# A change to a kernel

A Trainium2 kernel in Tile. Each change is traced through the code before it is run; then its result is given, and at the end why.

## The inputs

From the reference program:

~~~python
D_MODEL = 1024
BATCH = 1
SEQ = 256
DEPTH = 2
CHUNK = 64
HEAD_DIM = 128
MIX_WIDTH = D_MODEL
RET_WIDTH = MIX_WIDTH // 2
SB_WIDTH = MIX_WIDTH - RET_WIDTH
N_RET_HEADS = RET_WIDTH // HEAD_DIM
N_SB_HEADS = SB_WIDTH // HEAD_DIM
D_FF = ((8 * D_MODEL // 3 + 255) // 256) * 256
SB_BLOCK = 128
ROPE_BASE = 10000.0
EPS = 1e-6
IN_WIDTHS = (RET_WIDTH, RET_WIDTH, RET_WIDTH, RET_WIDTH, SB_WIDTH, SB_WIDTH, SB_WIDTH)
IN_WIDTH = sum(IN_WIDTHS)
IN_SPLITS = tuple(int(c) for c in np.cumsum(IN_WIDTHS)[:-1])
GRID_W = 64
CTX_LEN = 256
N_MOD = 9
D_FF_2 = int(math.ceil(8 * D_MODEL / 3 / 128)) * 128
FFN_RES = 0.5
NEG_INF = -1e30
A_WIDTH = D_MODEL // 4
A_HEADS = 4
A_HEAD_DIM = A_WIDTH // A_HEADS
CHUNK_2 = 128
B_WIDTH = D_MODEL // 2
B_HEADS = 4
B_V_DIM = B_WIDTH // B_HEADS
B_QK_DIM = B_V_DIM // 2
C_WIDTH = D_MODEL // 4
C_HEAD_DIM = 64
C_HEADS = C_WIDTH // C_HEAD_DIM
C_KV_HEADS = 2
C_GROUP = C_HEADS // C_KV_HEADS
WINDOW = 128
BLK = 128
W_UV_A = 2 * A_WIDTH
def setup_inputs(seed=0):
    out = dict(first_inputs(seed))
    for name, value in second_inputs(seed + 1).items():
        if name != "x":
            out[name + "_2"] = value
    return out
def setup_inputs(seed=0):
    import zlib
    import numpy as np
    out = dict(_drawn_inputs(seed))
    spreads = {}
    factors = {'ret_norm_g': 5.776,
     'sb_norm_g': 3.325,
     'norm2_g': 3.087,
     'final_g': 2.813,
     'norm_pre_2': 4.546,
     'norm_post_2': 5.186,
     'gmlp_v_gain_2': 25.357,
     'gmlp_b_s_2': 73.425,
     'diff_subln_2': 200.0,
     'swa_sink_2': 8.0}
    for name, (base, spread) in spreads.items():
        noise = np.random.default_rng([zlib.crc32(name.encode()), seed]).standard_normal(out[name].shape)
        drawn = base * np.exp(spread * noise) if base else spread * noise
        out[name] = __import__('jax').numpy.asarray(drawn.astype(out[name].dtype))
    for name, factor in factors.items():
        out[name] = (out[name] * factor).astype(out[name].dtype)
    return out
~~~

## The kernel

This version passes the check below. Parts that the changes do not touch are left out, as marked.

~~~python
import math
import inspect
from contextlib import ExitStack
import numpy as np
import concourse.bass as bass
import concourse.tile as tile
from concourse import mybir
from concourse._compat import with_exitstack
F32 = mybir.dt.float32
F32R = mybir.dt.float32r
I32 = mybir.dt.int32
AF = mybir.ActivationFunctionType
# ... lines 13 to 15 left out
P = 128
D = 1024
S = 256
KT = D // P
DEPTH = 2
DFF = 2816
NJ = DFF // P
EPS = 1e-6
# ... lines 24 to 26 left out
GW = 1024
R_SLOTS = 5
RAW_SLOTS = 4
# ... lines 30 to 35 stand in the diff
MP0 = 2
CLS_H = 0.5
CLS_T = 0.5
# ... lines 39 to 47 left out
PR_H = 0
# ... lines 49 to 51 left out
L_TR = -3500.0
# ... lines 53 to 125 left out
CLASS = {"part": 3, "head": CLS_H, "tr": CLS_T, "post": CLS_P, "row_last": CLS_R, "row_add": CLS_A, "rfac": CLS_F,
# ... lines 127 to 129 left out
class Meter:
    def __init__(self):
        self.free = {"v": 0.0, "a": 0.0, "pe": 0.0}
        self.at, self.last = 0.0, None
        self.act_set = None
        self.spawned = []
    def op(self, e, ns):
        at = self.at if e == self.last else self.at + LATENCY[self.last]
        self.at = self.free[e] = max(at, self.free[e]) + ns
        self.last = e
# ... lines 140 to 145 stand in the diff
        n = 1
        for d in args[1 if op == "tensor_reduce" else 0].shape[1:]:
            n *= d
        aps = sum(1 for a in list(args[2:]) + [kw.get(x) for x in ("bias", "scale", "accum_out")]
                  if a is not None and hasattr(a, "shape"))
# ... lines 151 to 156 left out
        if self.name == "a":
            if op == "activation" and args[2].name in ACT_SET and ACT_SET[args[2].name] != self.meter.act_set:
                self.meter.act_set = ACT_SET[args[2].name]
                self.meter.op("a", 1283.0)
# ... lines 161 to 166 left out
    def __getattr__(self, op):
        f = getattr(self.eng, op)
        if op == "dma_start":
            return f
        def go(*args, **kw):
# ... lines 172 to 177 stand in the diff
        self.pe = PE_NS.get(kind, 0)
        self.banks = BANKS.get(kind, 1) if self.pe else 0
        self.start = self.done = None
        self.cls = CLASS.get(kind, 1)
        self.first = False
        self.keep = 0
        self.frees = 0
        self.live = 0
        self.end = 0.0
class Tail:
    def __init__(self, gen, unit, at, last, n):
        self.gen, self.unit, self.at, self.last, self.n = gen, unit, at, last, n
        self.after(next(gen))
# ... lines 191 to 196 stand in the diff
        super().__init__()
        self.name, self.prio = name, prio
    def add(self, kind, fn, grans=(), deps=()):
        u = Unit(kind, fn, tuple(grans), tuple(deps), self)
        for g in u.grans:
            g.left += 1
        self.append(u)
        return u
def run(streams, grans, r_slots, raw_slots, load, split, meter):
    for i, g in enumerate(grans):
# ... lines 207 to 210 left out
    free = meter.free
# ... lines 212 to 223 left out
        at = 0.0
# ... lines 225 to 229 left out
    def runway():
        w = 0.0
        seen = set()
        for s in streams:
            for u in s[pos[s]:pos[s] + 24]:
# ... lines 235 to 238 left out
                if any(d.start is None and d not in seen for d, _ in u.deps):
# ... lines 240 to 243 left out
    def finish(u):
        nonlocal banks
        u.done = u.end
        banks += u.banks - u.keep + u.frees
        if u.first:
            for _ in range(raw_slots):
                issue(0.0)
    def add_tail(gen, u, at, last):
        nonlocal n_tail
        n_tail += 1
        tails.append(Tail(gen, u, at, last, n_tail))
        if u is not None:
            u.live += 1
    def take_spawned(u):
        todo, meter.spawned = meter.spawned, []
# ... lines 259 to 265 stand in the diff
        take_spawned(u)
        if nxt is not None:
            x.after(nxt)
            return
        tails.remove(x)
        if u is None:
            if x.n_piece % 2 == 1:
                ready_at.append(x.at + LATENCY[x.last])
# ... lines 274 to 278 left out
        if u.live == 0:
            finish(u)
    while True:
        best = None
        jobs = []
        for s in streams:
# ... lines 285 to 305 left out
            if best is None or (at, s.prio) < best[:2]:
                best = (at, s.prio, u)
        i, p = divmod(piece, 2)
        cls_w = 2
        at_w = None
        if i < len(grans) and i < len(raw_at) and (i < r_slots or grans[i - r_slots].free is not None):
            at_w = raw_at[i] if i < r_slots else max(raw_at[i], grans[i - r_slots].free)
        if at_w is not None or any(x.unit is None for x in tails):
            n = len(ready_at)
            left = 4 - (piece - 2 * n)
            if t + runway() - (max(free["v"], free["a"]) + left * SPLIT) < SLACK:
                cls_w = CLS_W
        if at_w is not None:
# ... lines 319 to 329 stand in the diff
            return
        if best is not None and (job is None or best[0] <= job[0]):
            at, _, u = best
# ... lines 333 to 337 left out
            meter.at, meter.last, free["pe"] = at, None, at
            f = u.fn()
            t = free["pe"] + 35.0
            if at < cold:
                t += min(t - at, (cold - at) / 2)
            meter.at = max(meter.at, t)
            for g in u.grans:
                g.start = at
                g.left -= 1
                if g.left == 0:
                    g.free = t
# ... lines 349 to 355 left out
        b, cls, at, u, x = job
# ... lines 357 to 377 left out
def tile_two_blocks(ctx: ExitStack, tc, io, out):
    nc = tc.nc
    meter = Meter()
    V, A = Engine(nc.vector, "v", meter), Engine(nc.scalar, "a", meter)
# ... lines 382 to 385 left out
    hl_p = ctx.enter_context(tc.tile_pool(name="hl_p", bufs=R_SLOTS))
    wk = ctx.enter_context(tc.tile_pool(name="wk", bufs=1))
    sm = ctx.enter_context(tc.tile_pool(name="sm", bufs=4))
    ps_mm = ctx.enter_context(tc.tile_pool(name="ps_mm", bufs=8, space=PSUM))
# ... lines 390 to 392 left out
    dr = ctx.enter_context(tc.tile_pool(name="dr", bufs=1, space=bass.MemoryType.DRAM))
    res = [wk.tile([P, 2, D], F32, name=f"res{c}") for c in range(2)]
    X, H = 0, 1
    vecs = cpool.tile([P, 306], F32, name="vecs")
    V_N1, V_N2, V_RET, V_SB, V_SUB = 0, 16, 32, 40, 48
    V_C, V_PRE, V_POST, V_BM = 50, 66, 114, 162
    sc = cpool.tile([P, 2, KT], F32, name="sc")
    modt = [cpool.tile([P, 2, 72], F32, name=f"modt{l}") for l in range(DEPTH)]
    gain = [[cpool.tile([P, 3, KT], F32, name=f"gain{l}{c}") for c in range(2)] for l in range(DEPTH)]
    coefd = [dr.tile([48, P], F32, name=f"coefd{l}") for l in range(DEPTH)]
    lamt = cpool.tile([P, DEPTH], F32, name="lamt")
    sinkt = cpool.tile([P, DEPTH, 4], F32, name="sinkt")
    subg = cpool.tile([P, DEPTH], F32, name="subg")
# ... lines 406 to 412 stand in the diff
        return wk.tile(shape, F32, tag="t2k", name=name, bufs=4)
    def t1k(shape, name):
        return wk.tile(shape, F32, tag="t1k", name=name, bufs=3)
# ... lines 416 to 425 left out
    def mm3(ps, lh, ll, rh, rl, first, last):
        PE.matmul(ps, lh, rh, start=first, stop=False)
        PE.matmul(ps, lh, rl, start=False, stop=False)
        PE.matmul(ps, ll, rh, start=False, stop=last)
    def proj(ps, gs, y):
        for k in range(KT):
            for m, g in enumerate(gs):
                mm3(ps[:, m, :], wsl(g, 0, k, 0, P), wsl(g, 1, k, 0, P), y[:, 0, k, :], y[:, 1, k, :],
                    k == 0 and m == 0, k == KT - 1 and m == 1)
    def proj_t(ps, gp, y):
        for b in range(2):
            for k in range(KT):
                g = gp[k // 4]
                mm3(ps[:, b, :], y[:, 0, k, b * P:(b + 1) * P], y[:, 1, k, b * P:(b + 1) * P],
# ... lines 440 to 453 stand in the diff
                V.scalar_tensor_tensor(y, a, 1.5, y, op0=ALU.add, op1=ALU.mult)
        return y
# ... lines 456 to 476 stand in the diff
    def tail_of(*stages):
        def gen():
            for eng, fn in stages:
# ... lines 480 to 500 stand in the diff
                    ytile[c] = wk.tile([P, 2, KT, S], F32R, tag=f"y{c}", name=f"y{c}")
                y, z = ytile[c], box["z"]
                ps = mm_ps([P, 2, S], "mm_y")
                for j in range(2):
                    k = 2 * i + j
                    for b in range(2):
                        PE.transpose(ps[:, j, b * P:(b + 1) * P], z[:, b, k * P:(k + 1) * P], ident)
                def tail():
                    ks = [(2 * i + j, ps[:, j, :]) for j in range(2)]
                    yield A
                    for k, q in ks:
                        if shift_of is None:
                            A.activation(y[:, 0, k, :], q, AF.Copy, scale=gain_of(k))
                        else:
                            A.activation(y[:, 0, k, :], q, AF.Identity, bias=shift_of(k), scale=gain_of(k))
                    yield V
                    if shift_of is None:
                        for k, q in ks:
                            V.scalar_tensor_tensor(y[:, 1, k, :], q, gain_of(k), y[:, 0, k, :],
                                                   op0=ALU.mult, op1=ALU.subtract)
                        return
                    t = [t1k([P, S], "t") for _ in range(2)]
                    for (k, q), t_ in zip(ks, t):
                        V.scalar_tensor_tensor(t_, q, gain_of(k), y[:, 0, k, :], op0=ALU.mult, op1=ALU.subtract)
                    for (k, q), t_ in zip(ks, t):
# ... lines 526 to 532 stand in the diff
        return u
    def pre_raw(gain_of, deps_lo, deps_hi, keep):
        box = {}
        def tr(i):
            def fn():
                if i == 0:
                    ytile[X] = wk.tile([P, 2, KT, S], F32R, tag="y0", name="y0")
                y = ytile[X]
                ps = mm_ps([P, 2, S], "mm_y")
                for j in range(2):
                    for b in range(2):
                        PE.transpose(ps[:, j, b * P:(b + 1) * P], res[X][:, b, (2 * i + j) * P:(2 * i + j + 1) * P],
                                     ident)
                def tail():
                    ks = [(2 * i + j, ps[:, j, :]) for j in range(2)]
                    yield A
                    for k, q in ks:
                        A.activation(y[:, 0, k, :], q, AF.Copy, scale=gain_of(k))
                    yield V
                    for k, q in ks:
                        V.scalar_tensor_tensor(y[:, 1, k, :], q, gain_of(k), y[:, 0, k, :],
                                               op0=ALU.mult, op1=ALU.subtract)
                return tail
            return fn
# ... lines 557 to 563 stand in the diff
            bcast(ps, box["r"])
            def tail():
                yield A
                w = wk.tile([P, 3, S], F32, tag=keep, name="rfac")
                box["rb"], box["cos"], box["sin"] = w[:, 0], w[:, 1], w[:, 2]
                A.copy(w[:, 0], ps[:, :S])
                yield V
                if keep == "B0":
                    V.tensor_mul(w[:, 1:3], T1["rope1"].rearrange("p (c n) -> p c n", c=2),
                                 w[:, 0:1].to_broadcast([P, 2, S]))
# ... lines 574 to 604 stand in the diff
                    if mode == "sb":
                        t = wk.tile([P, 2, D], F32, tag=f"A{c}", name=f"fo{c}")
                        fo[c] = [[t[:, x, y * 512:(y + 1) * 512] for y in range(2)] for x in range(2)]
                    else:
                        fo[c] = [[None, None], [None, None]]
                if mode == "sb":
                    ps = mm_ps([P, 512], "mm_r")
                else:
                    if first:
                        fo[c][b][e] = mm_ps([P, 512], "mm_f")
                    ps = fo[c][b][e]
                op, cl = (True, True) if mode == "sb" else (first, last)
                for k in range(2):
                    xh, xl = (t[:, b * P:(b + 1) * P] for t in src_of(k))
                    mm3(ps, xh, xl, wsl(gp[e], 0, k, 0, 512), wsl(gp[e], 1, k, 0, 512),
                        op and k == 0, cl and k == 1)
                def tail():
                    if mode == "sb":
                        if first:
                            yield A
                            A.copy(fo[c][b][e], ps)
                        else:
                            yield V
                            V.tensor_add(fo[c][b][e], fo[c][b][e], ps)
# ... lines 629 to 641 stand in the diff
            u.banks = int(first or mode == "sb")
            u.keep = int(first and mode != "sb")
            u.frees = int(last and mode == "res")
# ... lines 645 to 651 stand in the diff
            def fn():
                y = ytile[c]
                ps = mm_ps([P, 2, S], "mm_c")
                proj(ps, (gg[j], gu[j]), y)
                def tail():
                    if fac is None:
                        yield A
                        sg = t1k([P, S], "sg")
                        A.activation(sg, ps[:, 0, :], AF.Silu)
                        yield V
                        V.tensor_mul(sg, sg, ps[:, 1, :])
                    else:
                        yield V, fac["u"]
                        gu_ = t2k([P, 2, S], "gu")
                        sg = gu_[:, 0]
                        V.tensor_mul(gu_, ps, fac["rb"].unsqueeze(1).to_broadcast([P, 2, S]))
                        yield A
                        A.activation(sg, sg, AF.Silu)
                        yield V
                        V.tensor_mul(sg, sg, gu_[:, 1])
                    yield A
                    if j == 0:
                        abox["t"] = wk.tile([P, 4, 2, S], F32R, tag=f"B{c}", name=f"a{c}")
                    hl = abox["t"][:, j % 4]
                    A.copy(hl[:, 0, :], sg)
                    yield V
                    V.tensor_sub(hl[:, 1, :], sg, hl[:, 0, :])
                    abox[j] = hl
                return tail
            cols[j] = st.add("col", fn, grans=[gg[j], gu[j]], deps=dep if j == 0 else ())
            pace.append(cols[j])
        def row(s):
            def src(k):
# ... lines 685 to 691 stand in the diff
                row(j // 2 - 1)
        return row(NJ // 2 - 1)
    def load_m(ap, n):
# ... lines 695 to 698 left out
    def load_rows(ap, n):
        return [[Gran(ap[i * GC:(i + 1) * GC, 512 * e:512 * (e + 1)].rearrange("(k p) n -> p k n", p=P), "row")
                 for e in range(2)] for i in range(n)]
# ... lines 702 to 704 left out
    sx = Stream("x", 2)
    sh = Stream("h", PR_H)
# ... lines 707 to 711 left out
    pace0, pace1 = [], []
# ... lines 713 to 748 left out
        ps = at_ps([P, 512], "at_v")
# ... lines 750 to 752 left out
        ps = at_ps([P, 512], "at_v")
        n = [(16, 50), (66, 96), (162, 72), (234, 72)]
        for r, (at, m) in zip(tok["rows"], n):
# ... lines 756 to 762 left out
        V.tensor_reduce(sl, pr, axis=AX.X, op=ALU.add)
# ... lines 764 to 771 left out
    u.first = True
    u_s1 = sx.add("start1", start1)
    u_s2 = sat.add("start2", start2, deps=[(u_s1, 25000.0)])
    mod_done = {}
    totals = {}
    def mod_units(l, lo, hi, pace, after, buffers):
# ... lines 778 to 786 left out
            def fn():
                if g == g0 and c == 0:
                    M["raw"], M["acc"] = buffers()
                    for n in range(len(M["raw"])):
                        load(g + n)
                r = M["raw"][g % len(M["raw"])]
                if k == 0:
                    V.tensor_scalar_mul(M["acc"][i % 2][c], r, sc[:, c, k:k + 1])
                else:
                    V.scalar_tensor_tensor(M["acc"][i % 2][c], r, sc[:, c, k:k + 1], M["acc"][i % 2][c],
                                           op0=ALU.mult, op1=ALU.add)
                if c == 1:
                    load(g + len(M["raw"]))
            return fn
        def total(i, c, e):
            def fn():
                ps = mm_ps([P, 4, P], "mm_t")
                m = modt[l][:, c, 8 * i + 4 * e:8 * i + 4 * e + 4]
                for j in range(4):
                    PE.transpose(ps[:, j, :], M["acc"][i % 2][c][:, (4 * e + j) * P:(4 * e + j + 1) * P], ident)
                def tail():
                    yield V
                    V.tensor_reduce(m, ps, axis=AX.X, op=ALU.add)
                    at = V_BM + 72 * l + 8 * i + 4 * e
                    V.tensor_add(m, m, vecs[:, at:at + 4])
                return tail
            return fn
        def fin(j):
            cf = sm.tile([P, 2, KT], F32, tag="cf", name="cf", bufs=1)
            pre = vecs[:, V_PRE + (l * 3 + j) * 8:V_PRE + (l * 3 + j) * 8 + 8]
            post = vecs[:, V_POST + (l * 3 + j) * 8:V_POST + (l * 3 + j) * 8 + 8]
# ... lines 818 to 836 left out
        for g in range(g0, g1):
            i, k = divmod(g, 8)
            dep = ([(u_part, MGAP)] if g > g0 else [(pace, 0.0)]) + after
# ... lines 840 to 850 left out
    def mgain(l, c, j):
        return lambda k: gain[l][c][:, j, k:k + 1]
    def mshift(l, c, j):
        return lambda k: modt[l][:, c, 24 * j + k:24 * j + k + 1]
# ... lines 855 to 860 left out
    def block1_layer(l, dep):
        gw = load_mix(io["w_in"][l], IN1 // GC, (4, 5, 12, 13))
        B = {}
# ... lines 864 to 873 left out
        u, fac = pre_raw(lambda k: vecs[:, V_N1 + 8 * l + k:V_N1 + 8 * l + k + 1], *dep, "B0")
        first = [(u, L_TR)]
        ev = {}
        def rope(name, gi):
            def fn():
                ps = mm_ps([P, 2, S], "mm_c")
                proj(ps, gw[gi], ytile[X])
                def tail():
                    yield V, fac["u"]
                    hb = gi % 2
                    dst = B[name][:, 2 * hb:2 * hb + 2, :]
                    t2 = t2k([P, 2, S], "rt")
                    cos = fac["cos"].unsqueeze(1).to_broadcast([P, 2, S])
                    V.tensor_mul(dst, ps, cos)
                    for a, b in ((0, 64), (64, 0)):
                        sn = fac["sin"][b:b + 64].unsqueeze(1).to_broadcast([64, 2, S])
                        V.tensor_mul(t2[a:a + 64], ps[b:b + 64], sn)
                    V.tensor_add(dst, dst, t2)
                return tail
            return fn
        def plain(name, gi, scale):
            def fn():
                if gi == 10:
                    alloc1()
                ps = mm_ps([P, 2, S], "mm_c")
                proj(ps, gw[gi], ytile[X])
                def tail():
                    yield V, fac["u"]
                    hb = gi % 2
                    dst = B[name][:, 2 * hb:2 * hb + 2, :]
                    rb = fac["rb"].unsqueeze(1).to_broadcast([P, 2, S])
                    if scale != 1.0:
                        V.scalar_tensor_tensor(dst, ps, scale, rb, op0=ALU.mult, op1=ALU.mult)
                    else:
                        V.tensor_mul(dst, ps, rb)
                    if name == "rg":
                        yield A
                        A.activation(dst, dst, AF.Silu)
                return tail
            return fn
        def tokm(name, gi):
            def fn():
                ps = mm_ps([P, 2, GC], "mm_c")
                proj_t(ps, gw[gi], ytile[X])
                def tail():
                    yield A, fac["u"]
                    hb = gi % 2
                    for b in range(2):
                        A.mul(B[name][:, b, hb * GC:(hb + 1) * GC], ps[:, b, :], fac["r"][:, b:b + 1])
                return tail
            return fn
        order = [(plain("sk", 10, 1.0), 10, "sk0"), (plain("sq", 8, 128 ** -0.5), 8, "sq0"),
# ... lines 926 to 930 left out
        for fn, gi, nm in order:
            ev[nm] = sx.add("rope1" if nm[:2] in ("rk", "rq") else "proj", fn, grans=gw[gi], deps=first)
            first = ()
# ... lines 934 to 940 left out
        for h in range(4):
# ... lines 942 to 959 left out
            def r3(h=h):
                ps = at_ps([P, 512], "at_m")
                PE.matmul(ps[:, :S], T1["sb1"][:, C_ONED:C_ONED + P], B["ro"][:, h, :], start=True, stop=True)
                def tail():
# ... lines 964 to 966 left out
                    A.activation(B["rq2"][:, h, :], B["ro"][:, h, :], AF.Square)
                return tail
            ret.append((r1, r2, r3))
        def head_stats(src, name):
            def f():
                ps = st_ps("st_h")
                for h in range(4):
                    for b in range(2):
                        PE.matmul(ps[:, 2 * h + b:2 * h + b + 1], B[src][:, h, b * P:(b + 1) * P], onec[:, 0:1],
# ... lines 976 to 982 stand in the diff
        for h in range(4):
            def s1(h=h):
                ps = at_ps([P, 512], "at_z")
                scores(ps, B["sk"], B["sq"], h)
                def tail():
                    yield A
                    if h % 2 == 0:
                        B["zz"] = wk.tile([P, 2, 384], F32, tag="p", name="z", bufs=3)
                    z = B["zz"][:, h % 2, :]
                    e = t2k([P, 384], "e")
                    A.copy(z, ps[:, :384])
                    A.activation(e, ps[:, :384], AF.Abs)
                    A.activation(e, e, AF.Exp, scale=-1.0)
                    A.activation(e, e, AF.Ln, bias=1.0)
                    yield V
                    sp = t2k([P, 384], "sp")
# ... lines 999 to 1072 left out
        def sdep(part, h):
            i = h // 2
            return [[(ev[f"sk{i}"], 0.0), (ev[f"sq{i}"], 0.0)], [], [(ev[f"sv{i}"], 0.0)]][part]
# ... lines 1076 to 1079 left out
        us = sat.add("hstat", head_stats("sq2", "srs"), deps=[(u, 0.0)])
        usa = sat.add("happly", sapply, deps=[(us, 0.0)])
# ... lines 1082 to 1084 left out
        go = load_rows(io["w_out"][l], 4)
        for n_, i in enumerate((2, 3, 0, 1)):
            dep = [(ura, 0.0)] if i == 0 else ([(usa, 0.0)] if i == 2 else ())
# ... lines 1088 to 1094 stand in the diff
                ctab[X] = wk.tile([P, D], F32, tag="coef0", name="fing")
# ... lines 1096 to 1116 stand in the diff
        return [t[:, x, :] for t in r for x in range(2)], [[a[:, x, 0, :], a[:, x, 1, :]] for x in range(2)]
    def mod_buf2():
        r = wk.tile([P, 2, D], F32, tag="k2", name="modraw")
        r2 = [wk.tile([P, D], F32, tag="p", name="modraw", bufs=3) for _ in range(2)]
        a = wk.tile([P, 2, D], F32, tag="v2", name="modacc")
        a2 = [wk.tile([P, D], F32, tag="wt", name="modacc", bufs=2) for _ in range(2)]
        return [r[:, 0, :], r[:, 1, :]] + r2, [[a[:, 0, :], a[:, 1, :]], a2]
    mod_units(0, 0, 2, pace0[1], [(u_s2, 0.0)], mod_buf1)
    urk.deps += ((totals[0, 1], 0.0),)
    mod_units(0, 2, 4, pace0[23], [(u_s2, 0.0)], mod_buf1)
# ... lines 1127 to 1129 left out
    def open2():
        for b in range(2):
            for e in range(2):
                sq_piece(H, b, e, rpiece(H, b, e))
        C2["t"] = wk.tile([P, N_C2], F32, tag="c2", name="tab_c2")
        G.dma_start(C2["t"], io["tab_c2"])
    u_open = sh.add("start1", open2, deps=[(usa1, 0.0), (mod_done[0, 0], 0.0), (totals[0, 3], 0.0)])
    u_open.pe = u_open.banks = 0
    ORDER = [5, 6, 7, 8, 9, 2, 3, 4, 1, 0]
    def attn2(l, c, main, gw, kv_only, dep, kvdeps):
        B = {}
# ... lines 1141 to 1166 left out
        def step(name, fn, g, deps=(), after=None):
# ... lines 1168 to 1184 left out
        def roped(name, gi, dst_of, scale, nop, deps=()):
            box = {}
            def fn():
                if name == "kb0":
                    alloc()
                ps = colps(gi)
                def tail():
                    yield A
                    t = dst_of() if c == H else t2k([P, 2, S], "kr")
                    if scale == 1.0:
                        A.copy(t, ps)
                    else:
                        A.mul(t, ps, scale)
                    box["t"] = t
                return tail
# ... lines 1200 to 1203 left out
            def fn():
                ps = mm_ps([P, 2, GC], "mm_c")
                proj_t(ps, gw[7 + i], ytile[c])
                def tail():
                    yield A
                    A.copy(K2["v"][:, n0:n0 + 2, i * GC:(i + 1) * GC], ps)
                return tail
            step(f"vb{i}", fn, gw[7 + i])
        def kcvc():
            box = {}
            def fn():
                ps = colps(9)
                def tail():
                    yield A
                    t = t2k([P, 2, S], "kcr")
                    A.copy(t, ps)
                    box["t"] = t
                return tail
            def after():
# ... lines 1223 to 1227 left out
                def tail():
                    yield A
                    A.copy(K2["vc"][:, n0:n0 + 2, :].rearrange("p b n -> p (b n)"), ps[:, :S])
                    if c == X:
                        yield from rot()
# ... lines 1233 to 1237 left out
        def uvv():
            def fn():
                ps = mm_ps([P, 2, GC], "mm_c")
                proj_t(ps, gw[1], ytile[c])
                def tail():
                    yield A
                    vf = B["gv"]
                    A.activation(vf, ps, AF.Gelu_apprx_tanh)
                    yield V
                    v = vf.rearrange("p b n -> p (b n)").rearrange("p (a d) -> p a d", d=64)
                    q = t2k([P, 8, 64], "t2")
# ... lines 1249 to 1255 stand in the diff
                    V.tensor_mul(vf, vf, K2["vg"].unsqueeze(1).to_broadcast([P, 2, GC]))
                return tail
            step("v", fn, gw[1])
        def uvu():
            def fn():
                ps = colps(0)
                return tail_of((A, lambda: A.activation(B["gu"], ps, AF.Gelu_apprx_tanh)))
            step("u", fn, gw[0])
        roped("kb0", 5, lambda: K2["k"][:, 0:2, half], 1.0, 1, [dep] + ([(totals[l, 8], 0.0)] if c == H else kvdeps[:1]))
# ... lines 1265 to 1271 left out
        if c == H or l == DEPTH - 1:
            def layer_consts():
                ws = t2k([P, 4, P], "wsr")
                nc.sync.dma_start(ws, io["gmlp_w_s_2"][l].rearrange("h p q -> p h q"))
# ... lines 1276 to 1297 left out
        def ptile():
            return wk.tile([P, 2, 512], F32, tag="p", name="p", bufs=3)
        def small():
            return sm.tile([P, 8], F32, tag="sx", name="sx", bufs=5)
# ... lines 1302 to 1323 left out
        for h in range(4):
            for b in range(2):
# ... lines 1326 to 1349 left out
                def avf(h=h):
# ... lines 1351 to 1354 left out
                    def tail():
# ... lines 1356 to 1358 left out
                        A.activation(B["bq"], ps[:, :S], AF.Square)
                    return tail
                def bst(h=h):
                    if h == 0:
                        B["brv"] = sm.tile([P, 8], F32, tag=f"brv{c}", name="brv", bufs=1)
                    ps = st_ps("st_h")
                    for e in range(2):
                        PE.matmul(ps[:, e:e + 1], B["bq"][:, e * P:(e + 1) * P], onec[:, 0:1], start=True, stop=True)
                    def tail():
# ... lines 1368 to 1374 stand in the diff
                              (avf, [(ev["vb0"], 0.0), (ev["vb1"], 0.0)], bst) if b == 1 else None))
        for v in range(2):
            for g in range(2):
                for b in range(2):
                    hh = v * 2 + g
                    def sc(v=v, g=g, b=b, hh=hh):
# ... lines 1381 to 1383 left out
                        def tail():
# ... lines 1385 to 1390 left out
                            yield from soft([(p, ps, x)], sinkt[:, l, hh:hh + 1])
# ... lines 1392 to 1424 left out
                    V.tensor_add(t[:, i], ps[:, i], K2["bs"][:, i, :].unsqueeze(1).to_broadcast([P, 2, P]))
                tf = t.rearrange("p i b n -> p i (b n)")
                V.tensor_mul(tf, tf, B["gu"])
# ... lines 1428 to 1450 left out
        post = []
        last = ub = None
        for i in range(len(items)):
# ... lines 1454 to 1457 left out
            todo, post = post, []
# ... lines 1459 to 1476 left out
        while post:
            todo, post = post, []
# ... lines 1479 to 1481 left out
    def own_end(f, nc_, nr):
        gg, gu, gd = f
        own = []
        def new(g):
            own.append(Gran(g.ap, g.kind))
            return own[-1]
        r = [list(gg), list(gu), [list(q) for q in gd]]
        for j in range(NJ):
            if j >= NJ - nc_:
                r[0][j], r[1][j] = new(gg[j]), new(gu[j])
            for s in ([j // 2 - 1] if j >= 3 and j % 2 == 1 else []) + ([NJ // 2 - 1] if j == NJ - 1 else []):
                if s >= NJ // 2 - nr:
                    r[2][s] = [new(g) for g in gd[s]]
        gd[-1][1].then = own
        return r
    def own_start(fh, fx, n):
        own = []
        for j in range(n):
            for i in range(2):
                fx[i][j] = Gran(fh[i][j].ap, "m")
# ... lines 1502 to 1508 stand in the diff
        f0 = (load_m(io["ffn_w_gate_2"][l, 0], NJ), load_m(io["ffn_w_up_2"][l, 0], NJ),
              load_rows(io["ffn_w_down_2"][l, 0], 11))
        gw = load_mix(io["w_in_2"][l], 10, (1, 7, 8))
        qcw = io["w_in_2"][l][:, 4 * GC:5 * GC].rearrange("(k p) (v g d) -> p k v g d", p=P, v=2, g=2)
        gw[4] = [Gran([qcw[:, :, v, g, :] for v in range(2)], "m") for g in range(2)]
        go = [load_rows(io["w_out_2"][l], 4) for _ in range(2)]
        f1 = (load_m(io["ffn_w_gate_2"][l, 1], NJ), load_m(io["ffn_w_up_2"][l, 1], NJ),
              load_rows(io["ffn_w_down_2"][l, 1], 11))
        ff = {H: (f0, f1), X: (own_end(f0, OWN_C, OWN_R), f1 if last else own_end(f1, OWN_C, OWN_R))}
        go_x = [g for i in (1, 2, 0, 3) for g in go[X][i]]
        if last:
            pass
        else:
            (f1[1][OWN_A - 1] if OWN_A else go[H][3][1]).then += go_x
            own_start(f1, ff[X][1], OWN_A + OWN_B)
# ... lines 1524 to 1536 stand in the diff
            od, ev = attn2(l, c, main, gw, last and c == H, (u, L_TR), kvdeps)
            if c == H:
# ... lines 1539 to 1541 left out
            for n_, i in enumerate((1, 2, 0, 3)):
                def src(k, i=i, c=c):
                    o = otile[c]
# ... lines 1545 to 1565 stand in the diff
                    if g.idx is None:
                        g.idx = len(seen)
                        seen.append(g)
    def load(i):
# ... lines 1570 to 1572 left out
        if isinstance(g.ap, list):
            for e, ap in enumerate(g.ap):
# ... lines 1575 to 1595 left out
def kernel(**inputs):
# ... lines 1597 to 1602 left out
    arrays, io = {}, {}
    tabs = const_tables()
    for name in _INS + list(tabs):
        a = tabs[name] if name in tabs else _np.ascontiguousarray(inputs[name])
        arrays[f"in_{name}_dram"] = a
        io[name] = nc.dram_tensor(f"in_{name}_dram", a.shape, _mybir.dt.from_np(a.dtype), kind="ExternalInput").ap()
# ... lines 1609 to 1613 left out
~~~

## The check

Each version is built for the chip and then run in the instruction-level simulator with its race detector on. The run must end, and the outputs must be finite and agree with the reference within bounds. A version can fail by a data race, a semaphore race, a deadlock, NaN or inf, wrong values, a read of memory that it has not written, or a refusal by the build. The simulator fills memory that was never written with NaN and refuses most reads of bytes that still belong to an earlier tile. Tile gives a tile its slot at its first write; tiles of one tag take their slots in the order in which the code first writes them, while other ready work may be reordered; a deadlock over slots is found when the kernel is built. The race detector takes semaphore waits and drains, with what follows from them, as order. Queue order serves between TensorE's matmuls and transposes, except in the row-tile case below; on another engine it does not order a compute instruction's write after an earlier compute instruction's read, whatever the distance. It also counts as data races, when nothing orders them, two engines on one PSUM bank and 32-partition quadrant, reads included; two matmuls from different row tiles of one tiling mode into one bank and quadrant; and two Pool instructions in which different Q7 cores both read or both write the same 16 partitions, the cores being counted from each operand's start partition. A wait on an engine's compute instruction covers its earlier compute instructions. Most reads of SBUF or PSUM bytes last written under another tensor's name are refused, padding included.

## Change 1, to the kernel above

~~~diff
--- before.py
+++ after.py
@@ -30,6 +30,8 @@
 SLACK = 2500.0
 SPLIT = 620.0
 CLS_W = 0
+CHAIN = 130.0
+BONUS = 150.0
 DIST = 2
 XMODE = "ps"
 MGAP = 0.0
@@ -140,6 +142,7 @@
     def spawn(self, gen):
         self.spawned.append((gen, self.at, self.last))
 class Engine:
+    chained = False
     def __init__(self, eng, name, meter):
         self.eng, self.name, self.meter = eng, name, meter
     def ns(self, op, args, kw):
@@ -172,6 +175,8 @@
             self.meter.op(self.name, self.ns(op, args, kw))
             return f(*args, **kw)
         return go
+class Chained:
+    name, chained = "v", True
 class Unit:
     def __init__(self, kind, fn, grans, deps, stream):
         self.kind, self.fn, self.grans, self.deps, self.stream = kind, fn, grans, deps, stream
@@ -191,6 +196,7 @@
     def after(self, y):
         e, self.dep = y if isinstance(y, tuple) else (y, None)
         self.eng = e.name
+        self.chained = e.chained
 class Stream(list):
     __hash__ = object.__hash__
     def __init__(self, name, prio):
@@ -259,7 +265,7 @@
         for gen, at, last in todo:
             add_tail(gen, u, at, last)
     def advance(x):
-        meter.at, meter.last = x.at, x.last
+        meter.at, meter.last = x.at + (CHAIN if x.chained and x.last == "v" else 0.0), x.last
         nxt = next(x.gen, None)
         x.at, x.last = meter.at, meter.last
         u = x.unit
@@ -319,11 +325,14 @@
             jobs.append((max(at_w, free["a"]), cls_w, at_w, None, None))
         for x in tails:
             at = x.at if x.eng == x.last else x.at + LATENCY[x.last]
+            if x.chained and x.last == "v":
+                at += CHAIN
             if x.dep is not None:
                 if x.dep.done is None:
                     continue
                 at = max(at, x.dep.done)
-            jobs.append((max(at, free[x.eng]), cls_w if x.unit is None else x.unit.cls, x.at, x.unit, x))
+            b = max(at, free[x.eng]) - (BONUS if x.chained else 0.0)
+            jobs.append((b, cls_w if x.unit is None else x.unit.cls, x.at, x.unit, x))
         job = min(jobs, key=lambda j: j[:3]) if jobs else None
         if job is None and best is None:
             assert all(pos[s] == len(s) for s in streams), [(s.name, pos[s], len(s)) for s in streams]
@@ -406,7 +415,7 @@
     ytile = [None, None]
     otile = [None, None]
     fo = [None, None]
-    ssq = [None, None]
+    ssq = {}
     u_half = {}
     ctab = [None, None]
     def t2k(shape, name):
@@ -440,14 +449,18 @@
                     wsl(g, 0, k % 4, 0, GC), wsl(g, 1, k % 4, 0, GC), k == 0, k == KT - 1)
     def rsqrt_small(v):
         n = v.shape[1]
-        t = sm.tile([P, 2, 8], F32, tag="rs_t", name="rs_t")[:, :, :n]
+        t = sm.tile([P, 2, 8], F32, tag="rs_t", name="rs_t", bufs=6)[:, :, :n]
         y, w = t[:, 0, :], t[:, 1, :]
         a = sm.tile([P, 8], F32, tag="rs_a", name="rs_a")[:, :n]
+        yield Chained
         V.tensor_scalar(y.bitcast(I32), v.bitcast(I32), -0.5, float(0x5F3759DF),
                         op0=ALU.mult, op1=ALU.add)
+        yield Chained
         V.scalar_tensor_tensor(w, y, -0.5, v, op0=ALU.mult, op1=ALU.mult)
         for i in range(3):
+            yield Chained
             V.tensor_mul(a, y, w)
+            yield Chained
             if i < 2:
                 V.scalar_tensor_tensor(t, a.unsqueeze(1).to_broadcast([P, 2, n]), 1.5, t, op0=ALU.add, op1=ALU.mult)
             else:
@@ -456,21 +469,22 @@
     def rstd_from(ps, n, inv):
         v = sm.tile([P, 8], F32, tag="rs_v", name="rs_v")[:, :n]
         V.tensor_scalar(v, ps, inv, EPS, op0=ALU.mult, op1=ALU.add)
-        return rsqrt_small(v)
+        return (yield from rsqrt_small(v))
     def bcast(rb, y):
         for j in range(y.shape[1]):
             PE.matmul(rb[:, j * P:(j + 1) * P], y[:, j:j + 1].to_broadcast([P, P]), ident,
                       start=True, stop=True)
     def sq_piece(c, b, e, src):
-        if b == 0 and e == 0:
-            ssq[c] = sm.tile([P, 2, 2], F32, tag=f"ssq{c}", name="ssq", bufs=2)
-        A.activation(t2k([P, 512], "sq"), src, AF.Square, scale=D ** -0.5, accum_out=ssq[c][:, e, b:b + 1])
+        if e == 0:
+            ssq[c, b] = sm.tile([P, 2], F32, tag=f"ssq{c}{b}", name="ssq", bufs=2)
+        A.activation(t2k([P, 512], "sq"), src, AF.Square, scale=D ** -0.5, accum_out=ssq[c, b][:, e:e + 1])
     def rpiece(c, b, e):
         return res[c][:, b, e * 512:(e + 1) * 512]
-    def rstd_tok(c):
-        v = sm.tile([P, 8], F32, tag="rs_v", name="rs_v")[:, :2]
-        V.scalar_tensor_tensor(v, ssq[c][:, 0, :], EPS, ssq[c][:, 1, :], op0=ALU.add, op1=ALU.add)
-        return rsqrt_small(v)
+    def rstd_tok(c, bs):
+        v = sm.tile([P, 8], F32, tag="rs_v", name="rs_v")[:, :len(bs)]
+        for i, b in enumerate(bs):
+            V.scalar_tensor_tensor(v[:, i:i + 1], ssq[c, b][:, 0:1], EPS, ssq[c, b][:, 1:2], op0=ALU.add, op1=ALU.add)
+        return (yield from rsqrt_small(v))
     def sq_tail(c, b, e, src):
         yield A
         sq_piece(c, b, e, src)
@@ -480,21 +494,23 @@
                 yield eng
                 fn()
         return gen()
-    def pre_units(st, c, gain_of, shift_of, deps):
+    def pre_units(st, c, gain_of, shift_of, of, deps):
         box = {}
-        def head():
-            yield V
-            r = rstd_tok(c)
-            z = wk.tile([P, 2, D], F32, tag=f"A{c}", name=f"z{c}")
-            box["z"] = z
-            def second():
-                yield A
-                for e in range(2):
-                    A.mul(z[:, 1, e * 512:(e + 1) * 512], rpiece(c, 1, e), r[:, 1:2])
-            meter.spawn(second())
-            for e in range(2):
-                V.tensor_scalar_mul(z[:, 0, e * 512:(e + 1) * 512], rpiece(c, 0, e), r[:, 0:1])
-        u = st.add("head", head, deps=deps)
+        def head(b):
+            def fn():
+                yield V, of[b]
+                r = yield from rstd_tok(c, (b,))
+                if "z" not in box:
+                    box["z"] = wk.tile([P, 2, D], F32, tag=f"A{c}", name=f"z{c}")
+                z = box["z"]
+                def second():
+                    yield A
+                    A.mul(z[:, b, 512:], rpiece(c, b, 1), r)
+                meter.spawn(second())
+                yield V
+                V.tensor_scalar_mul(z[:, b, :512], rpiece(c, b, 0), r)
+            return fn
+        us = [st.add("head", head(b), deps=deps) for b in range(2)]
         def tr(i):
             def fn():
                 if i == 0:
@@ -526,7 +542,7 @@
                         V.tensor_scalar_add(y[:, 1, k, :], t_, shift_of(k))
                 return tail
             return fn
-        d = [(u, 0.0)]
+        d = [(u, 0.0) for u in us]
         for i in range(4):
             u = st.add("tr", tr(i), deps=d)
             d = ()
@@ -557,7 +573,8 @@
         for i in range(4):
             u = sx.add("tr", tr(i), deps=deps_hi if i == 2 else deps_lo if i == 0 else ())
         def factors():
-            box["r"] = rstd_tok(X)
+            yield V
+            box["r"] = yield from rstd_tok(X, (0, 1))
         uf = sat.add("rfac", factors, deps=[(u, 0.0)])
         def spread():
             ps = st_ps("st_rb")
@@ -574,31 +591,34 @@
             return tail
         box["u"] = sat.add("rbc", spread, deps=[(uf, 0.0)])
         return u, box
-    def post_units(st, c, mode, deps):
-        def fn():
-            yield V
-            r = rstd_tok(c)
-            for n in range(4):
+    def post_units(st, c, mode, u, final=False):
+        def post(b):
+            def fn():
                 yield V
-                b, e = divmod(n, 2)
-                f = fo[c][b][e]
-                if n >= 2:
-                    V.tensor_mul(f, f, ctab[c][:, e * 512:(e + 1) * 512])
-                V.scalar_tensor_tensor(rpiece(c, b, e), f, r[:, b:b + 1], rpiece(c, b, e),
-                                       op0=ALU.mult, op1=ALU.add)
-                meter.spawn(sq_tail(c, b, e, rpiece(c, b, e)))
-        u = st.add("post", fn, deps=deps)
-        u.frees = 4 if mode == "ps" else 0
-        return u
+                r = yield from rstd_tok(c, (b,))
+                for e in range(2):
+                    yield V
+                    V.scalar_tensor_tensor(rpiece(c, b, e), fo[c][b][e], r, rpiece(c, b, e),
+                                           op0=ALU.mult, op1=ALU.add)
+                    if not final:
+                        meter.spawn(sq_tail(c, b, e, rpiece(c, b, e)))
+                if final:
+                    nc.sync.dma_start(out[0, b * P:(b + 1) * P, :], res[X][:, b, :])
+            return fn
+        us = []
+        for b, d in enumerate((u_half[c], u)):
+            us.append(st.add("post", post(b), deps=[(d, 0.0)]))
+            us[b].frees = 2 if mode == "ps" else 0
+        return us
     def coef_unit(st, l, c, j):
         def fn():
             ctab[c] = wk.tile([P, D], F32, tag=f"coef{c}", name=f"coef{c}")
             r = (2 * j + c) * 8
             G.dma_start(ctab[c], coefd[l][r:r + 8, :].rearrange("k p -> (k p)").unsqueeze(0).to_broadcast([P, D]))
         st.add("none", fn, deps=[(mod_done[l, j], 0.0)])
-    def row_units(st, c, gp, src_of, first, last, mode, deps):
+    def row_units(st, c, gp, src_of, first, last, mode, deps, by_token=True):
         u = None
-        order = ((0, 0), (0, 1), (1, 0), (1, 1)) if last and mode != "res" else ((0, 0), (1, 0), (0, 1), (1, 1))
+        order = ((0, 0), (0, 1), (1, 0), (1, 1)) if last and by_token else ((0, 0), (1, 0), (0, 1), (1, 1))
         for n_, (b, e) in enumerate(order):
             def fn(b=b, e=e, n_=n_):
                 if first and n_ == 0:
@@ -629,13 +649,19 @@
                     elif mode == "res" and last:
                         yield V
                         V.tensor_add(rpiece(c, b, e), rpiece(c, b, e), ps)
-                    if last:
+                    if not last:
+                        return
+                    f = rpiece(c, b, e) if mode == "res" else fo[c][b][e]
+                    if mode == "res" or n_ < 3:
                         yield A
-                        sq_piece(c, b, e, rpiece(c, b, e) if mode == "res" else fo[c][b][e])
-                        if mode != "res" and 1 <= n_ < 3:
-                            yield V
-                            f = fo[c][0][n_ - 1]
-                            V.tensor_mul(f, f, ctab[c][:, (n_ - 1) * 512:n_ * 512])
+                        sq_piece(c, b, e, f)
+                    if mode != "res":
+                        yield V
+                        t = f
+                        if n_ == 3:
+                            meter.spawn(sq_tail(c, b, e, f))
+                            fo[c][b][e] = t = t2k([P, 512], "ft")
+                        V.tensor_mul(t, f, ctab[c][:, e * 512:(e + 1) * 512])
                 return tail if mode == "sb" or last else None
             kind = "row_last" if last else "row_add" if mode == "sb" else "row"
             u = st.add(kind, fn, grans=[gp[e]], deps=deps if n_ == 0 else ())
@@ -645,7 +671,7 @@
             if last and n_ == 1:
                 u_half[c] = u
         return u
-    def ffn(st, c, gg, gu, gd, mode, dep, pace, fac=None):
+    def ffn(st, c, gg, gu, gd, mode, dep, pace, fac=None, by_token=True):
         abox = {}
         cols = {}
         def col(j):
@@ -685,7 +711,7 @@
                 t = abox[2 * s + k]
                 return t[:, 0, :], t[:, 1, :]
             return row_units(st, c, gd[s], src, s == 0, s == NJ // 2 - 1, mode,
-                             [(cols[2 * s + 1], 0.0)])
+                             [(cols[2 * s + 1], 0.0)], by_token)
         for j in range(NJ):
             col(j)
             if j >= 3 and j % 2 == 1:
@@ -976,7 +1002,7 @@
                                   start=True, stop=True)
                 def tail():
                     yield V
-                    B[name] = rstd_from(ps[:, :8], 8, 1.0 / P)
+                    B[name] = yield from rstd_from(ps[:, :8], 8, 1.0 / P)
                 return tail
             return f
         sbu = []
@@ -1088,7 +1114,7 @@
             def src(k, i=i):
                 o = otile[X]
                 return o[:, 0, 2 * i + k, :], o[:, 1, 2 * i + k, :]
-            u = row_units(sx, X, go[i], src, n_ == 0, n_ == 3, "res", dep)
+            u = row_units(sx, X, go[i], src, n_ == 0, n_ == 3, "res", dep, False)
         u, fac2 = pre_raw(lambda k: vecs[:, V_N2 + 8 * l + k:V_N2 + 8 * l + k + 1], [(u_half[X], 0.0)], [(u, 0.0)], "A0")
         if l == DEPTH - 1:
             def fg():
@@ -1096,21 +1122,22 @@
                 G.dma_start(ctab[X], io["final_g"].unsqueeze(0).to_broadcast([P, D]))
             sx.add("none", fg)
         u = ffn(sx, X, load_m(io["w_gate"][l], NJ), load_m(io["w_up"][l], NJ),
-                load_rows(io["w_down"][l], 11), "res", [(u, L_TR)], pace0, fac2)
+                load_rows(io["w_down"][l], 11), "res", [(u, L_TR)], pace0, fac2, l == DEPTH - 1)
         return ([(u_half[X], 0.0)], [(u, 0.0)]), usa, ev["sk0"]
     dep = [(u_s1, 0.0)], [(u_s1, 0.0)]
     for l in range(DEPTH):
         dep, usa1, urk = block1_layer(l, dep)
-    def fin_norm():
-        yield V
-        r = rstd_tok(X)
-        for b in range(2):
+    def fin_norm(b):
+        def fn():
+            yield V
+            r = yield from rstd_tok(X, (b,))
             for e in range(2):
                 yield V
-                V.scalar_tensor_tensor(rpiece(X, b, e), rpiece(X, b, e), r[:, b:b + 1],
+                V.scalar_tensor_tensor(rpiece(X, b, e), rpiece(X, b, e), r,
                                        ctab[X][:, e * 512:(e + 1) * 512], op0=ALU.mult, op1=ALU.mult)
                 meter.spawn(sq_tail(X, b, e, rpiece(X, b, e)))
-    u_fin = sx.add("fin_norm", fin_norm, deps=dep[1])
+        return fn
+    u_fin = [sx.add("fin_norm", fin_norm(b), deps=dep[b]) for b in range(2)]
     def mod_buf1():
         a = wk.tile([P, 2, 2, D], F32, tag="y1", name="modacc")
         r = [wk.tile([P, 2, D], F32, tag=t, name="modraw") for t in ("k2", "v2")]
@@ -1249,7 +1276,7 @@
                     V.tensor_mul(q, v, v)
                     ss = sm.tile([P, 8], F32, tag="gss", name="gss", bufs=2)
                     V.tensor_reduce(ss, q, axis=AX.X, op=ALU.add)
-                    r = rstd_from(ss, 8, 1.0 / 64)
+                    r = yield from rstd_from(ss, 8, 1.0 / 64)
                     yield V
                     V.tensor_mul(v, v, r.unsqueeze(2).to_broadcast([P, 8, 64]))
                     yield V
@@ -1368,7 +1395,7 @@
                         yield V
                         V.tensor_scalar(B["brv"][:, 2 * h:2 * h + 2], ps[:, 0:2], 1.0 / P, EPS, op0=ALU.mult, op1=ALU.add)
                         if h == 3:
-                            B["brs"] = rsqrt_small(B["brv"])
+                            B["brs"] = yield from rsqrt_small(B["brv"])
                     return tail
                 d = [(ev[f"kb{h // 2}"], 0.0), (ev[f"qb{h // 2}"], 0.0)]
                 items.append(("sc2", sc, d, (tr, trp),
@@ -1502,7 +1529,7 @@
                 own.append(fx[i][j])
         if n:
             fh[1][n - 1].then += own
-    cur = {X: [(u_fin, 0.0)], H: [(u_open, 0.0)]}
+    cur = {X: u_fin, H: [u_open, u_open]}
     pace = {}
     for l in range(DEPTH):
         last = l == DEPTH - 1
@@ -1524,13 +1551,13 @@
         hev = None
         for c, main in ((H, sh), (X, sx)):
             mode = "sb" if c == H else XMODE
-            u = pre_units(main, c, mgain(l, c, 0), mshift(l, c, 0), cur[c] + [(mod_done[l, 0], 0.0)])
+            u = pre_units(main, c, mgain(l, c, 0), mshift(l, c, 0), cur[c], [(mod_done[l, 0], 0.0)])
             coef_unit(main, l, c, 0)
             u = ffn(main, c, *ff[c][0], mode, [(u, L_TR)] + (dep[1] if c == H and l == 0 else []), pace.setdefault((l, c, 0), []))
             if c == H:
                 mod_units(l, 4, 9, pace[l, H, 0][MP0], [], mod_buf2)
-            u = post_units(main, c, mode, [(u, 0.0)])
-            u = pre_units(main, c, mgain(l, c, 1), mshift(l, c, 1), [(u, 0.0), (mod_done[l, 1], 0.0)])
+            u = post_units(main, c, mode, u)
+            u = pre_units(main, c, mgain(l, c, 1), mshift(l, c, 1), u, [(mod_done[l, 1], 0.0)])
             kvdeps = [] if c == H else [(hev[k], 0.0) for k in ("kb0", "kb1", "kcvc", "vb1")]
             if not (last and c == H):
                 coef_unit(main, l, c, 1)
@@ -1545,21 +1572,16 @@
                     return o[:, 0, 2 * i + k, :], o[:, 1, 2 * i + k, :]
                 u = row_units(main, c, go[c][i], src, n_ == 0, n_ == 3, "ps", [od[i]])
             att_end[l, c] = od[3][0]
-            u = post_units(main, c, "ps", [(u, 0.0)])
-            u = pre_units(main, c, mgain(l, c, 2), mshift(l, c, 2), [(u, 0.0), (mod_done[l, 2], 0.0)])
+            u = post_units(main, c, "ps", u)
+            u = pre_units(main, c, mgain(l, c, 2), mshift(l, c, 2), u, [(mod_done[l, 2], 0.0)])
             coef_unit(main, l, c, 2)
             u = ffn(main, c, *ff[c][1], "ps" if last else mode, [(u, L_TR)], pace.setdefault((l, c, 1), []))
-            u = post_units(main, c, "ps" if last else mode, [(u, 0.0)])
-            cur[c] = [(u, 0.0)]
+            cur[c] = post_units(main, c, "ps" if last else mode, u, last)
         if l == 0:
             mod_units(1, 0, 4, pace[0, H, 1][MP0], [(att_end[0, X], 0.0)], mod_buf2)
-    def finish():
-        for b in range(2):
-            nc.sync.dma_start(out[0, b * P:(b + 1) * P, :], res[X][:, b, :])
-    sx.add("none", finish, deps=cur[X])
     raws = {}
     seen = []
-    for st in (sx[:sx.index(u_fin)], sh, sx):
+    for st in (sx[:sx.index(u_fin[0])], sh, sx):
         for u in st:
             for g in u.grans:
                 for g in [g] + g.then:
~~~

### Trace

1. Hunks in order.
- `CHAIN`, `BONUS`, `chained`, `Chained`, `advance`, job list: emission order only.
- `ssq` becomes a dict.
- `rsqrt_small` becomes a generator; `rs_t` gets `bufs=6`, while `rs_a` and `rs_v` keep `sm`'s 4.
- `sq_piece`: tag `ssq{c}{b}`, [P,2], bufs 2, allocated at `e == 0`.
- `rstd_tok(c, bs)`: per token block.
- `pre_units`: two heads, gated by `yield V, of[b]`; tag `A{c}`.
- `factors`: generator.
- `post_units`: two units, `frees` 2 each, output DMA when `final`.
- `row_units`: `by_token`; the `ctab` product moves into the tails; new `ft` tile on tag `t2k` (bufs 4).
- `ffn` and block-1 calls pass `by_token`; the call sites use `yield from`.
- `fin_norm`, `cur`: per block; `finish` removed.

2. Is the arithmetic kept? Each `fo[c][b][e]` must meet `ctab` once. The last row unit now does `V.tensor_mul(t, f, ctab[c][:, e*512:(e+1)*512])` for n_ = 0..3, and `post` multiplies by `ctab` no more. For n_ < 3 `sq_piece` is written before the in-place product. For n_ = 3 the square is spawned and runs later, but the product goes to `ft`, so `f` is still unscaled. The residual update keeps its values.

3. Operands. `r` is now `y` of shape [P,1], a view of `rs_t`, fp32 in SBUF: legal as the scalar of `A.mul`, `tensor_scalar_mul` and `scalar_tensor_tensor`. With n = 1, `t` is [P,2,1] and `a` broadcasts to [P,2,1]. `tensor_mul(t, f, ctab)` has one PSUM input at most, which the Trainium skill's "PSUM — Partial Sum Buffer" sets as the VectorE limit. At n_ = 3 in "ps" mode ScalarE and VectorE both read bank `fo[c][1][1]`; that page calls this a collision. It is one tile, and Tile serialises two engines on one bank of a tensor.

4. Who writes `ssq[c,b]` before each read? By-token order is (0,0),(0,1),(1,0),(1,1). `u_half` is n_ = 1, so `post(0)` waits for the unit that squares (0,1); (0,0) has its square earlier in the same class. `post(1)` waits for n_ = 3; `take_spawned(u)` raises `u.live`, so `done` includes the spawned square. The other order (0,0),(1,0),(0,1),(1,1) still has e = 0 before e = 1 per block, and there `u_half` covers columns 0..511 of both blocks, which `pre_raw`'s `tr(0)`, `tr(1)` need. `l == DEPTH - 1` selects by-token only where `fin_norm(b)` uses `dep[b]`. Heads read after `of[b].done`, which includes post's spawned squares. `open2` writes all four H pieces.

5. Does `post(0)` replace an `ssq` still needed? Its squares allocate `ssq[c,0]` anew after its own `rstd_tok` read the old one; `ssq[c,1]` has another tag. Two generations, bufs 2: enough.

6. PSUM count. The old unit freed 4; the new pair frees 2 + 2. The n_ = 3 bank is really free earlier than counted, which is the safe side. `post(0)` needs no bank to run.

7. Output. `final` is `last`; in the last layer H is `kv_only`, and the lines that end H's trip are left out. Each DMA reads `res[X][:, b, :]` after both e updates of that block; b = 0, 1 cover rows 0..255. Skipped squares have no later reader.

8. Tag `A{c}`, one slot. In "sb" mode (H) `fo` is a single tile on `A1`, and `z` takes the same tag. Can `head(0)` now start before `post(1)` has read `fo`? Heads carry only `deps=[mod_done]`; the gate is `of[0]`, which is `post(0)`. Previously the head waited for the whole post. Sequence for H: n_ = 3 tail does add, product into `ft` on V, spawned square on A, then `post(1)` runs `rstd_tok`. `post(1)` reads `fo[1][1][0]`, in the `A1` tile, at its e = 0 update. `head(0)` needs `post(0)`'s chain (about 9 V ops with gaps), two updates, two squares, then its own chain before writing `z`.

9. Race of the two paths in emission order. `post(0)` starts after n_ = 1; n_ = 2 and n_ = 3 cost 6 matmuls of 512 columns each on PE, then tails. `post(1)` thus starts roughly one to two row units later than `post(0)`, and needs one chain to reach its read. `head(0)` needs `post(0)` complete plus one chain. Streams advance in order, and `head(0)` stands after `post(1)` in the stream, so `head(0)` cannot start before `post(1)` starts, that is, after n_ = 3 is done. From there both run one chain of equal length: `post(1)` first started, then update e = 0; `head(0)` then allocates `z`. The order of the two is close.

10. What if `z` is written first? `V.tensor_scalar_mul(z[:, 0, :512], ...)` needs the slot, released only after all readers of `fo`. The last reader of the `A1` tile is `post(1)` e = 0, since e = 1 reads `ft`. That reader takes its data from its own chain, `res` and `fo`, not from `z`, but under `tc.manual_schedule()` a `z` write emitted first on VectorE would stand ahead of it and deadlock the build. The spawned `A.mul` to `z` needs the slot likewise, and `post(1)`'s squares are not needed for the release.

11. Small tags under interleaving. `t` and `a` are allocated before the first `yield Chained` but written afterwards. Each chain holds one `rs_v` (to the second op; the `brs` chain reads `brv` instead), one `rs_a` (to its end), one `rs_t` (until `r`'s last reader). Chains that can overlap include `post(1)` and `head(0)` per stream, two streams, plus `sat` statistics. Five at once would exceed 4 `rs_a` slots. Long-lived `rs_t`: `fac["r"]` until `tokm`, `srs`, the retention statistic, `brs`. In block 1 that is `fac.r` plus two statistics; bufs rose from 4 to 6. First writes keep code order, and, queue order apart, an earlier holder needs no later `rs_t` write to finish in the printed lines.

12. `ft` on `t2k`. It is held from n_ = 3's product to `post(1)` e = 1. Between them `sq` tiles cycle: each is written once and released at once. With both streams, two `ft` at most; two slots remain. The square feeding `post(1)` needs one slot: holders such as `kr` of the other stream release through their own later work. `kr` is held in `box` across a unit whose lines (1200 to 1203) are left out. A cycle would need four holders all waiting on later `t2k` writes; the printed lines show no such set.

13. Generators. `factors` now yields like the passing `head` did; how `run` treats generator units is left out. `spread` reads `box["r"]` after `uf.done`. `B[name]` and `brs` are set at tail end, so before `done`. `Chained` supplies `name` and `chained`, as `after` needs. Space grows by small `sm` tiles: two `rs_t` slots and four more `ssq` slots; the SBUF total cannot be formed.

14. Weighing. No fault is certain. Possible ones, in order: a slot deadlock at build on `t2k` or `A1` from the new interleaving, then an SBUF overflow. The riskiest new access is `head(0)`'s write of `z` while `fo` holds `A1`; `post(1)`'s e = 0 update depends on nothing that `z` produces, but it has to be emitted ahead of that write on VectorE, which is likely. The version is expected to pass.

Verdict before the run: it passes the check (chance of passing: 66 in 100).

### Result

The version passed the check.

## Why change 1 passed

A near version read memory that it had not written, or went out of bounds:

~~~text
RuntimeError: Attempt to read data for sbuf tensor ssq_7308 (id: 645) accessed memory that's potentially conflicting with
  - ssq_5051 (line 479, id: 442)
~~~

From that version to this one:

~~~diff
--- before.py
+++ after.py
@@ -416,5 +416,5 @@
     otile = [None, None]
     fo = [None, None]
-    ssq = [None, None]
+    ssq = {}
     u_half = {}
     ctab = [None, None]
@@ -476,12 +476,13 @@
                       start=True, stop=True)
     def sq_piece(c, b, e, src):
-        if b == 0 and e == 0:
-            ssq[c] = sm.tile([P, 2, 2], F32, tag=f"ssq{c}", name="ssq", bufs=2)
-        A.activation(t2k([P, 512], "sq"), src, AF.Square, scale=D ** -0.5, accum_out=ssq[c][:, e, b:b + 1])
+        if e == 0:
+            ssq[c, b] = sm.tile([P, 2], F32, tag=f"ssq{c}{b}", name="ssq", bufs=2)
+        A.activation(t2k([P, 512], "sq"), src, AF.Square, scale=D ** -0.5, accum_out=ssq[c, b][:, e:e + 1])
     def rpiece(c, b, e):
         return res[c][:, b, e * 512:(e + 1) * 512]
-    def rstd_tok(c, b=0, n=2):
-        v = sm.tile([P, 8], F32, tag="rs_v", name="rs_v")[:, :n]
-        V.scalar_tensor_tensor(v, ssq[c][:, 0, b:b + n], EPS, ssq[c][:, 1, b:b + n], op0=ALU.add, op1=ALU.add)
+    def rstd_tok(c, bs):
+        v = sm.tile([P, 8], F32, tag="rs_v", name="rs_v")[:, :len(bs)]
+        for i, b in enumerate(bs):
+            V.scalar_tensor_tensor(v[:, i:i + 1], ssq[c, b][:, 0:1], EPS, ssq[c, b][:, 1:2], op0=ALU.add, op1=ALU.add)
         return (yield from rsqrt_small(v))
     def sq_tail(c, b, e, src):
@@ -499,5 +500,5 @@
             def fn():
                 yield V, of[b]
-                r = yield from rstd_tok(c, b, 1)
+                r = yield from rstd_tok(c, (b,))
                 if "z" not in box:
                     box["z"] = wk.tile([P, 2, D], F32, tag=f"A{c}", name=f"z{c}")
@@ -574,5 +575,5 @@
         def factors():
             yield V
-            box["r"] = yield from rstd_tok(X)
+            box["r"] = yield from rstd_tok(X, (0, 1))
         uf = sat.add("rfac", factors, deps=[(u, 0.0)])
         def spread():
@@ -595,5 +596,5 @@
             def fn():
                 yield V
-                r = yield from rstd_tok(c, b, 1)
+                r = yield from rstd_tok(c, (b,))
                 for e in range(2):
                     yield V
@@ -1130,5 +1131,5 @@
         def fn():
             yield V
-            r = yield from rstd_tok(X, b, 1)
+            r = yield from rstd_tok(X, (b,))
             for e in range(2):
                 yield V
~~~

The weakest place is the sum of squares, once `post` and `fin_norm` became one unit per token block. `post(0)` waits only for `u_half[c]` and then spawns `sq_tail(c, 0, e, ...)`, which can be emitted before `post(1)` calls `rstd_tok`.

The deciding rule comes from the code and the check: `rstd_tok` reads whichever tile the Python name holds at emission, and bytes still belonging to an earlier tile are refused.

In the near version one [P, 2, 2] tile held both blocks, and `if b == 0 and e == 0:` rebound `ssq[c]`. After block 0's first square, block 1's `rstd_tok(c, b, 1)` read `ssq[c][:, 0, b:b + n]` of the new tile, a column nothing had yet written under that name. With `bufs=2` the slot held an older tile: `ssq_7308` was read over `ssq_5051`. The message names no unit; the reader is likely `post(1)` or `fin_norm(1)`. The same allocation line was safe in the kernel before the change, because one unit called `rstd_tok(c)` for both blocks before spawning any square.

This version writes `ssq[c, b] = sm.tile([P, 2], F32, tag=f"ssq{c}{b}", ...)` at `e == 0`, so block 0's squares rebind only `ssq[c, 0]`. Block 1's tile is rebound only after its own read. A chip run: not run.

The trace in hindsight. Steps 4 and 5 decided it: "`ssq[c,1]` has another tag" is what the near version lacked. Step 14 ranked the `z` write on `A1` as riskiest, though the fault that was met lay in `ssq`.

Step 13 is right in "four more `ssq` slots": tags go from 2 to 4 and slots from 4 to 8, though each tile shrinks from [P,2,2] to [P,2]; unpadded bytes per partition stay 64.

Steps 7, 12 and 13 rested on left-out lines; step 9 was a timing guess. The result settles, for this build, the deadlock doubts on `t2k`, `A1` and `rs_t`, and the SBUF space.

To carry over. When a unit that reads statistics for two token blocks and then rewrites them is split into one unit per block, check whether the first block's rewrite rebinds a shared tile name before the second block's read is emitted. Follow the name at emission order, not only the slot count of the tag.
